# A change to a kernel

A Trainium2 kernel in raw Bass. Each change is traced through the code before it is run; then its result is given, and at the end why.

## The inputs

From the reference program:

~~~python
D_MODEL = 1024
BATCH = 1
SEQ = 256
DEPTH = 2
MEM_LEN = 256
RET_HEADS = 4
RET_DK = 64
RET_DV = 128
RET_CHUNK = 128
GLA_HEADS = 4
GLA_DK = 64
GLA_DV = 128
GLA_CHUNK = 64
GLA_GATE_RANK = 16
GLA_GATE_TAU = 16.0
XA_HEADS = 4
XA_DH = D_MODEL // XA_HEADS
D_FF = 2816
ROPE_BASE = 10000.0
EPS = 1e-6
RET_W = RET_HEADS * RET_DV
GLA_W = GLA_HEADS * GLA_DV
MIX_W = RET_W + GLA_W
IN_SIZES = (
    RET_HEADS * RET_DK,
    RET_HEADS * RET_DK,
    RET_W,
    RET_W,
    GLA_HEADS * GLA_DK,
    GLA_HEADS * GLA_DK,
    GLA_W,
    GLA_GATE_RANK,
    GLA_W,
)
IN_DIM = sum(IN_SIZES)
kernel_name = "hybrid_retention_gla_macaron_block"
_drawn_inputs = setup_inputs
def setup_inputs(seed: int = 0) -> dict:
    key = jax.random.key(seed)
    ks = iter(jax.random.split(key, 40))
    f32 = jnp.float32
    def w(shape, fan_in):
        return jax.random.normal(next(ks), (DEPTH,) + shape, f32) * (fan_in ** -0.5)
    def gain(shape):
        return 1.0 + 0.02 * jax.random.normal(next(ks), (DEPTH,) + shape, f32)
    x = jax.random.normal(next(ks), (BATCH, SEQ, D_MODEL), f32)
    mem = jax.random.normal(next(ks), (BATCH, MEM_LEN, D_MODEL), f32)
    offset = jax.random.randint(next(ks), (BATCH, 1), 0, 4096, dtype=jnp.int32)
    positions = offset + jnp.arange(SEQ, dtype=jnp.int32)[None, :]
    return {
        "x": x, "mem": mem, "positions": positions,
        "ffn1_pre_g": gain((D_MODEL,)),
        "ffn1_w_gate": w((D_MODEL, D_FF), D_MODEL),
        "ffn1_w_up": w((D_MODEL, D_FF), D_MODEL),
        "ffn1_w_down": w((D_FF, D_MODEL), D_FF),
        "ffn1_post_g": gain((D_MODEL,)),
        "mix_pre_g": gain((D_MODEL,)),
        "w_in": w((D_MODEL, IN_DIM), D_MODEL),
        "w_a2": w((GLA_GATE_RANK, GLA_HEADS * GLA_DK), GLA_GATE_RANK),
        "b_a2": 0.01 * jax.random.normal(next(ks), (DEPTH, GLA_HEADS * GLA_DK), f32),
        "ret_norm_g": gain((RET_HEADS, RET_DV)),
        "gla_norm_g": gain((GLA_HEADS, GLA_DV)),
        "w_out": w((MIX_W, D_MODEL), MIX_W),
        "mix_post_g": gain((D_MODEL,)),
        "xa_pre_g": gain((D_MODEL,)),
        "xa_mem_g": gain((D_MODEL,)),
        "xa_w_q": w((D_MODEL, D_MODEL), D_MODEL),
        "xa_w_kv": w((D_MODEL, 2 * D_MODEL), D_MODEL),
        "xa_w_o": w((D_MODEL, D_MODEL), D_MODEL),
        "xa_post_g": gain((D_MODEL,)),
        "ffn2_pre_g": gain((D_MODEL,)),
        "ffn2_w_gate": w((D_MODEL, D_FF), D_MODEL),
        "ffn2_w_up": w((D_MODEL, D_FF), D_MODEL),
        "ffn2_w_down": w((D_FF, D_MODEL), D_FF),
        "ffn2_post_g": gain((D_MODEL,)),
    }
def setup_inputs(seed=0):
    import zlib
    import numpy as np
    out = dict(_drawn_inputs(seed))
    spreads = {}
    factors = {'ffn1_post_g': 2.715,
     'b_a2': 8.0,
     'ret_norm_g': 3.924,
     'gla_norm_g': 3.749,
     'xa_pre_g': 3.251,
     'xa_post_g': 2.999,
     'ffn2_pre_g': 4.783,
     'ffn2_post_g': 6.955}
    for name, (base, spread) in spreads.items():
        noise = np.random.default_rng([zlib.crc32(name.encode()), seed]).standard_normal(out[name].shape)
        drawn = base * np.exp(spread * noise) if base else spread * noise
        out[name] = __import__('jax').numpy.asarray(drawn.astype(out[name].dtype))
    for name, factor in factors.items():
        out[name] = (out[name] * factor).astype(out[name].dtype)
    return out
~~~

## The kernel

This version passes the check below. Parts that the changes do not touch are left out, as marked.

~~~python
from contextlib import ExitStack
import numpy as np
import concourse.bass as bass
from concourse import mybir
F32 = mybir.dt.float32
F32R = mybir.dt.float32r
BF16 = mybir.dt.bfloat16
I32 = mybir.dt.int32
I8 = mybir.dt.int8
ALU = mybir.AluOpType
ACT = mybir.ActivationFunctionType
AX = mybir.AxisListType
ds = bass.ds
P = 128
LAYERS = 2
D = 1024
TOK = 256
TT = TOK // P
KD = D // P
COL = 512
F = 2816
FU = F // (COL // 2)
# ... lines 23 to 26 left out
RANK = 16
XH = 4
EPS = 1e-6
TAU = 16.0
G_FFN1, G_MIX, G_MEM, G_XA, G_FFN2, G_HEAD = range(6)
# ... lines 32 to 53 stand in the diff
C_FFN = (0, C_FFN2)
HALVES = 2 * N_CH
assert N_CH % 2 == 0
PAIRS = [c for f in range(2) for c in (C_FFN[f], C_FFN[f] + FU + 4)] + [C_IN, C_OUT, C_O]
Q_IN = FU + 2
# ... lines 59 to 65 left out
N_Q = Q_FFN[1] + FU + 2
# ... lines 67 to 72 left out
PASSES = 2 * N_CH + XH
XUSE = [(t, a) for t in range(TT) for a in range(2)]
T_USES = [("x", 0, 1, 0), ("x", 0, 1, 1)] + [("h", 0, j) for j in range(FU)]
T_USES += [("x", 1, t, a) for t, a in XUSE]
T_USES += [("gqk", 0), ("gqk", 1), ("rqk", 0), ("rqk", 1)]
T_USES += [("mix", t, a) for t, a in XUSE]
T_USES += [("mem", t, a) for t, a in XUSE]
# ... lines 80 to 82 left out
T_USES += [("h", 1, j) for j in range(FU)]
T_USES += [("x", 4, 0, 0), ("x", 4, 0, 1)]
N_T = len(T_USES)
assert N_T % 2 == 0
SPLIT_USES = [u for u in T_USES if u[0] in ("x", "h", "mix", "mem")]
N_TS = len(SPLIT_USES)
LEVELS = [128, 64, 32, 16, 8, 4, 2, 1]
M_USES = ["z", "diag", "lv0", "lv1", "lv2", "rj0", "lv3", "rj1", "lv4", "lv5", "ro", "lv6", "lv7", "go",
          "s0", "s1"]
N_M = len(M_USES)
POOL_STEPS = 50
def program(nc, a, out):
    ctx = ExitStack()
    with ctx:
        def sb(name, shape, dt=F32, stack=ctx):
            return stack.enter_context(nc.sbuf_tensor(name, shape, dt))
        def sem(name):
            return ctx.enter_context(nc.semaphore(name))
        raw = sb("raw", [P, 4, 4, COL])
        w_hi = sb("w_hi", [P, 4, 4, COL], F32R)
        w_lo = sb("w_lo", [P, 4, 4, COL], F32R)
        x = sb("x", [P, TT, D])
        xT_hi = sb("xT_hi", [P, KD, TOK], F32R)
        xT_lo = sb("xT_lo", [P, KD, TOK], F32R)
        yg = sb("yg", [P, TT, D])
# ... lines 108 to 115 left out
        gains = sb("gains", [P, LAYERS * N_GAINS * KD])
        w_a2 = sb("w_a2", [RANK, LAYERS, 256])
# ... lines 118 to 124 stand in the diff
        junk_x = sb("junk_x", [P, D], BF16)
        half_neg = sb("half_neg", [P, 8])
# ... lines 127 to 175 left out
        with ExitStack() as region:
# ... lines 177 to 179 left out
            mT_hi = sb("mT_hi", [P, KD, TOK], F32R, region)
            mT_lo = sb("mT_lo", [P, KD, TOK], F32R, region)
# ... lines 182 to 197 left out
        tb = [ctx.enter_context(nc.psum_tensor(f"tb{i}", [P, COL], F32)) for i in range(2)]
        mb = [ctx.enter_context(nc.psum_tensor(f"mb{i}", [P, COL], F32)) for i in range(2)]
# ... lines 200 to 207 left out
        s_hi = sem("w_hi_ready")
        s_lo = sem("w_lo_ready")
        s_half = sem("first_half_used")
        s_acc = sem("pass_done")
        s_accf = [sem(f"acc_free{i}") for i in range(4)]
        s_t = sem("transposed")
        s_thi = sem("transposed_hi_copied")
        s_tev = sem("transposed_evacuated")
        s_m = [sem(f"mixer_bank_done{i}") for i in range(2)]
        s_mf = [sem(f"mixer_bank_free{i}") for i in range(2)]
        s_ysq = sem("y_squared")
        s_xsq = sem("x_squared")
        s_rpost = sem("r_post_ready")
# ... lines 221 to 223 left out
        s_gated = sem("gate_scaled")
        s_pool = sem("pool_step")
# ... lines 226 to 232 stand in the diff
        s_rrow = sem("r_row_ready")
        s_lsig = sem("log_sigmoid_step")
# ... lines 235 to 252 left out
        def half_no(l, ci, h):
            return l * HALVES + 2 * ci + h
        def pieces(nk):
            return ((0, 2), (2, nk))
        def t_no(l, use):
            if use[0] == "x" and use[1:3] == (0, 0):
                return l * N_T + use[3]
            return l * N_T + T_USES.index(use) + 2
        def t_bank(use):
            return (use[3] if use[:3] == ("x", 0, 0) else T_USES.index(use)) % 2
        def ts_no(l, use):
# ... lines 264 to 269 stand in the diff
            if ci in PAIRS:
                at = 2 * t
            elif ci - 1 in PAIRS:
                at = 2 * t - 1
            else:
                at = t
            return l * PASSES + 2 * ci + at + (XH if ci >= C_O else 0) + 1
# ... lines 277 to 284 left out
        def gated_no(l, f, j, t, i=None):
            at = 2 * t + j if j < 2 else 2 * j + t
            return l * 4 * FU + f * 2 * FU + at + (0 if i is None else i * 4)
        def bank(q, t):
            return 2 * (q % 2) + t
        def other(l):
            return l * -1 + 1
        def weight_src(ci, h, l, j=None):
# ... lines 293 to 299 stand in the diff
            flat = w.rearrange("l c p k -> (l c) p k")
            src = flat[ds(lay * n_cols + col, 1), :, (k0 + h * nk) * COL:(k0 + h * nk + nk) * COL]
            return src.rearrange("o p k -> (o p) k"), nk
        block = ctx.enter_context(nc.Block())
        @block.sync
        def _(sp):
            def load(l, ci, j=None, extra=0, halves=(0, 1)):
                for h in halves:
                    slot = (2 * ci + h) % 4
                    src, nk = weight_src(ci, h, l, j)
                    if not isinstance(l, int):
                        sp.wait_ge(s_lo, 4 * half_no(l, ci, h) + 4 * extra - 12)
                    sp.dma_start(raw[:, slot, 0:nk, :].rearrange("p k n -> p (k n)"), src).then_inc(s_raw[slot], 16)
            def load_post_gain(l, phase):
# ... lines 314 to 317 left out
                sp.dma_start(post_gain[:, :], src.to_broadcast([P, D])).then_inc(s_gain, 16)
            sp.dma_start(ident[:, :], a["ident"]).then_inc(s_first, 16)
            sp.dma_start(x[:, 0, :], a["x"][0:P, :]).then_inc(s_x_in[0], 16)
            sp.dma_start(gains[:, :], a["gains"]).then_inc(s_first, 16)
# ... lines 322 to 324 left out
            for dst, name in ((decay[:, :, :, :].rearrange("p e r i -> p (e r i)"), "decay"),
# ... lines 326 to 328 left out
                sp.dma_start(dst, a[name]).then_inc(s_const, 16)
# ... lines 330 to 339 left out
            with sp.Fori(0, LAYERS) as l:
                ffn_loads(l, 0)
                for ci in range(C_IN, C_FFN2 + 2):
                    if ci == C_IN + 4:
                        load_post_gain(l, 1)
                    if ci == C_K:
                        sp.wait_ge(s_of, l * 4 + 4)
                        sp.dma_start(mem_t[:, :, :], a["mem"].rearrange("(t p) d -> p t d", p=P)).then_inc(s_mem, 16)
# ... lines 348 to 351 left out
                load(l, N_CH)
                load(l, N_CH + 1)
# ... lines 354 to 359 left out
        @block.tensor
        def _(pe):
            def wait_acc(l, q, t, extra=0):
                pe.wait_ge(s_accf[bank(q, t)], acc_uses(l, q) + extra)
            def wait_split(use, l):
                pe.wait_ge(s_tev, t_no(l, use) + 1)
            def three(o, st_hi, st_lo, mv_hi, mv_lo, first, last):
                pe.matmul(o, st_hi, mv_hi, start=first, stop=False)
                pe.matmul(o, st_hi, mv_lo, start=False, stop=False)
# ... lines 369 to 375 stand in the diff
                for h in range(2):
                    slot = (2 * ci + h) % 4
# ... lines 378 to 386 stand in the diff
                        sl = slice(t * P, t * P + P)
                        mm = three(o[:, :], src_hi[:, ks, sl], src_lo[:, ks, sl], w_hi[:, slot, k, :],
                                   w_lo[:, slot, k, :], first and h == 0 and k == 0, last and h == 1 and k == nk - 1)
                        if t == 1 and k == nk - 1 and h == 0:
# ... lines 391 to 394 left out
            def column_pass(l, ci, q, t, src_hi, src_lo):
                wait_acc(l, q, t)
                for mt in range(2):
                    c = (2 * t + mt) * P
# ... lines 399 to 406 stand in the diff
                        if t == 1 and mt == 1 and h == 0:
                            mm.then_inc(s_half, 1)
                mm.then_inc(s_acc, 1)
            def transposes(l, use, pieces, extra=0):
                n = t_no(l, use)
                if use[:3] != ("x", 0, 0):
                    pe.wait_ge(s_tev, n - 1 + extra)
                for (lo, w), src in pieces:
                    rows = src.shape[1]
                    mm = pe.transpose(tb[t_bank(use)][0:rows, lo:lo + w], src, ident[:, :])
                mm.then_inc(s_t, 1)
# ... lines 418 to 430 left out
            def pair(l, ci, q, src, k_src=(0, 0), first=(True, True), last=(True, True), wait_tile=None,
                     mids=None, before_k=None, before_last=None):
                for t in range(TT):
                    for n in range(2):
                        if t == 1 and n == 1 and before_last is not None:
                            before_last()
                        if n == 0 and wait_tile is not None:
# ... lines 438 to 440 left out
            def ffn(l, f):
                c0, q0, phase = C_FFN[f], Q_FFN[f], (0, 3)[f]
                def up(j, i=0):
# ... lines 444 to 447 left out
                pair(l, c0, (q0, q0 + 1), (xT_hi, xT_lo), wait_tile=lambda t: wait_x(l, phase, t),
# ... lines 449 to 455 left out
                for d, (n, k0, nk) in enumerate(DOWN[:4]):
                    for t in range(TT):
                        if n == 0 and k0 == 0 and t == 0:
                            wait_split(("h", f, FU - 2), l)
                        if n == 0 and k0 + 2 * nk == KF:
                            wait_split(("h", f, FU - 1), l)
# ... lines 462 to 467 left out
            def wait_m(l, use, e):
                pe.wait_ge(s_mf[e], m_no(l, use))
# ... lines 470 to 493 left out
            def mixer(l):
                def after(k):
                    if k == 1:
                        pe.wait_ge(s_gal, l + 1)
# ... lines 498 to 593 left out
                pair(l, C_IN, (Q_IN, Q_IN + 1), (xT_hi, xT_lo), wait_tile=lambda t: wait_x(l, 1, t),
# ... lines 595 to 605 left out
            def scores(l, h):
                bk = h % 2
                use = "s0" if h < 2 else "s1"
                wait_m(l, use, bk)
# ... lines 610 to 630 left out
            with pe.Fori(0, LAYERS) as l:
# ... lines 632 to 634 left out
                def mix_split(t):
                    def wait(ks):
                        if ks % 4 == 0:
                            wait_split(("mix", t, ks // 4), l)
# ... lines 639 to 642 left out
                wait_split(("mem", 1, 1), l)
# ... lines 644 to 668 left out
                chunk_pass(l, C_V + 1, Q_V + 1, 1, mT_hi, mT_lo)
# ... lines 670 to 679 left out
                pair(l, C_O, (Q_O, Q_O + 1), (xT_hi, xT_lo), before_k={0: head_split},
                     before_last=lambda: x_transposes(l, 3, 0))
                ffn(l, 1)
# ... lines 683 to 692 stand in the diff
                act.wait_ge(s_raw[slot], (l * (HALVES // 4) + x1 + (2 * ci + h) // 4 + 1) * 16)
                if h == 0:
                    act.wait_ge(s_half, l * N_CH + ci + x1 * 2)
                elif ci == 1:
# ... lines 697 to 719 stand in the diff
                if not (phase == 0 and t == 0):
                    act.wait_ge(s_xsq, l * 8 + 2 * phase + t)
# ... lines 722 to 738 left out
            def ffn(l, f):
# ... lines 740 to 743 left out
                def h_hi(j, i):
                    if i is None:
                        dst = hT_hi[:, 2 * j:2 * j + 2, :]
                    else:
                        dst = hT_hi[:, ds(i * 4 + 2 * j, 2), :]
                    t_hi(l, ("h", f, j), dst, extra=0 if i is None else i * 2)
                def tanh(j, t, i):
# ... lines 751 to 756 left out
                    else:
                        act.wait_ge(s_gated, l * 4 * FU + f * 2 * FU + 2 * j + t - 1 + x1 * 4)
                    act.activation(th[:, t, :], acc[(q0 + j) % 2][t][:, 0:256], ACT.Tanh,
                                   scale=r_half[:, t:t + 1]).then_inc(s_tanh, 1)
                def up(j, i=None):
# ... lines 762 to 791 left out
            def exp_decay(l, n):
                act.wait_ge(s_tmp, l * 8 + n + 1)
                act.activation(dec[n % 2], dec[n % 2], ACT.Exp, scale=1.0 / TAU).then_inc(s_dec, 1)
            def head_outputs(l, use, g):
                for t in range(TT):
                    act.wait_ge(s_m[t], m_no(l, use) + 1)
# ... lines 798 to 801 left out
                    act.activation(o_sb[:, t, g * COL:(g + 1) * COL], mb[t][:, :], ACT.Copy).then_inc(s_mf[t], 1)
            def mixer(l):
                def project(c, t, dst, scale):
                    wait_pass(l, Q_IN + c, t)
                    act.activation(dst, acc[(Q_IN + c) % 2][t][:, :], ACT.Copy,
                                   scale=scale[:, t:t + 1]).then_inc(s_accf[bank(Q_IN + c, t)], 1)
                def gate_tanh(c, t):
                    wait_pass(l, Q_IN + c, t)
                    g = c - 4
                    act.activation(gate[:, t, g * COL:(g + 1) * COL], acc[(Q_IN + c) % 2][t][:, :], ACT.Tanh,
                                   scale=r_half[:, t:t + 1]).then_inc(s_gtanh, 1)
                def split_after(k):
                    ci = C_IN + k // 2
                    if k % 2 == 0:
# ... lines 816 to 823 stand in the diff
                act.wait_ge(s_rpre, l * 8 + 2 + 0 + 1)
                project(0, 0, gqk[:, 0, :], r_pre)
# ... lines 826 to 834 left out
                act.activation(lg, lg, ACT.Exp, scale=-1.0).then_inc(s_lsig, 1)
# ... lines 836 to 847 left out
                project(3, 0, v_tok[:, 0, 0:COL], r_pre)
                split_after(6)
                exp_decay(l, 5)
                project(3, 1, v_tok[:, 1, 0:COL], r_pre)
# ... lines 852 to 859 left out
                head_outputs(l, "go", 1)
                gate_tanh(5, 0)
# ... lines 862 to 868 stand in the diff
                mix_hi(1)
# ... lines 870 to 876 stand in the diff
                    if t == 1:
                        act.wait_ge(s_msq, l * 2 + 1)
# ... lines 879 to 893 left out
            def attention(l):
                def copy_out(q, t, dst):
                    wait_pass(l, q, t)
                    act.activation(dst, acc[q % 2][t][:, :], ACT.Copy).then_inc(s_accf[bank(q, t)], 1)
# ... lines 898 to 910 left out
                def exp_scores(h):
                    act.wait_ge(s_nb, l * XH + h + 1)
                    for t in range(TT):
                        ins = act.activation(pr[:, h, t, :], mb[h % 2][:, t * TOK:(t + 1) * TOK], ACT.Exp,
                                             bias=nbias[:, h, t:t + 1], scale=r_16[:, t:t + 1],
                                             accum_out=rsum[:, h, t:t + 1])
                    ins.then_inc(s_mf[h % 2], 1)
                def head_hi(h):
                    q = Q_AV + h // 2
                    wait_pass(l, q, h % 2)
                    act.activation(xT_hi[:, 2 * h:2 * h + 2, :], acc[q % 2][h % 2][:, :], ACT.Copy).then_inc(s_ohi, 1)
# ... lines 922 to 933 left out
                copy_out(Q_V + 1, 1, vx[:, 1, COL:2 * COL])
# ... lines 935 to 944 left out
            act.activation(cos_t[:, :, :], carg[:, :, :], ACT.Sin).then_inc(s_trig, 1)
            act.wait_ge(s_first, 32)
# ... lines 947 to 956 stand in the diff
                ffn(l, 0)
                mixer(l)
                mix_out(l)
                attention(l)
                ffn(l, 1)
# ... lines 962 to 989 stand in the diff
                if len(dst.shape) == 3:
                    src = src.rearrange("p (k n) -> p k n", k=dst.shape[1])
                dve.tensor_copy(dst, src).then_inc(s_tev, 1)
# ... lines 993 to 999 stand in the diff
                dve.wait_ge(s_ysq, y_no(l, phase, n, t) + 1)
                dve.tensor_tensor(yg[:, t, n * COL:(n + 1) * COL], acc[q % 2][t][:, :],
                                  post_gain[:, n * COL:(n + 1) * COL], ALU.mult).then_inc(s_accf[bank(q, t)], 1)
            def x_update(l, phase, q, t):
                dve.wait_ge(s_rpost, l * 8 + 2 * phase + t + 1)
                dve.wait_ge(s_accf[bank(q, t)], acc_uses(l, q) + 1)
                for n in range(2):
                    s = slice(n * COL, (n + 1) * COL)
                    dve.scalar_tensor_tensor(x[:, t, s], yg[:, t, s], r_post[:, t:t + 1], x[:, t, s],
                                             ALU.mult, ALU.add).then_inc(s_x, 1)
            def boundary(l, phase, q, ci):
                y_gain(l, phase, q, 1, 0)
                x_update(l, phase, q, 0)
                split_lo(l, ci + 1, 0)
# ... lines 1014 to 1020 left out
            def ffn(l, f):
# ... lines 1022 to 1030 left out
                def gated(j, t, i):
# ... lines 1032 to 1036 left out
                    dve.scalar_tensor_tensor(gt[:, t, :], th[:, t, :], 1.0, b[:, 0:256], ALU.add,
                                             ALU.mult).then_inc(s_gated, 1)
                    dve.wait_ge(s_gated, base)
                    dve.scalar_tensor_tensor(h_tok[:, j % 2, t, :], gt[:, t, :], c_half[:, t:t + 1], b[:, 256:512],
                                             ALU.mult, ALU.mult).then_inc(s_accf[bank(q0 + j, t)], 1)
                def up(j, i=None):
# ... lines 1043 to 1072 left out
            def mixer(l):
# ... lines 1074 to 1079 left out
                def level_out(n):
                    b = LEVELS[n]
                    for e in range(2):
# ... lines 1083 to 1088 left out
                        dst = pg[:, e].rearrange("p c (g two b) -> p c g two b", two=2, b=b)[:, :, :, 1, :]
# ... lines 1090 to 1093 left out
                        dve.copy_predicated(dst, msk, src).then_inc(s_mf[e], 1)
                def retention_mask(j):
                    for e in range(2):
                        dve.wait_ge(s_m[e], m_no(l, f"rj{j}") + 1)
                        w = TOK if j == 0 else P
                        dst = (pr0, pr1)[j][:, e]
                        dve.tensor_tensor(dst, mb[e][:, 0:2 * w].rearrange("p (r i) -> p r i", r=2),
                                          decay[:, e, :, 0:w], ALU.mult).then_inc(s_mf[e], 1)
                def head_squares(use, g):
                    for t in range(TT):
                        dve.wait_ge(s_mf[t], m_no(l, use) + 1)
# ... lines 1105 to 1107 left out
                def gate_z(c, t):
                    g = c - 4
                    dve.wait_ge(s_gtanh, l * 4 + 2 * g + t + 1)
                    s = gate[:, t, g * COL:(g + 1) * COL]
                    dve.scalar_tensor_tensor(s, s, 1.0, acc[(Q_IN + c) % 2][t][:, :], ALU.add,
                                             ALU.mult).then_inc(s_accf[bank(Q_IN + c, t)], 1)
                def mixed(c, t):
                    g = c - 4
                    q = Q_IN + c
                    dve.wait_ge(s_accf[bank(q, t)], acc_uses(l, q) + 1)
# ... lines 1118 to 1131 stand in the diff
                dve.wait_ge(s_rrow, l + 1)
                dve.tensor_tensor(gaT[:, :], mb[0][0:RANK, 0:TOK], r_row, ALU.mult).then_inc(s_mf[0], 1)
                split_lo(l, C_IN + 2, 1)
                dve.wait_ge(s_m[1], m_no(l, "z") + 1)
                dve.tensor_tensor(zb, mb[1][:, :].rearrange("p (r i) -> p r i", r=2),
                                  b_a2[:, ds(l * 2, 2)].unsqueeze(2).to_broadcast([P, 2, TOK]),
# ... lines 1138 to 1141 left out
                dve.scalar_tensor_tensor(zb, zb, 0.0, lg, ALU.min, ALU.subtract).then_inc(s_la, 1)
                dve.wait_ge(s_la, l + 1)
                for r in range(2):
                    for t in range(TT):
                        tile = slice(t * P, (t + 1) * P)
                        dve.tensor_tensor_scan(cum[:, r, tile], ones[:, :], zb[:, r, tile], 0.0,
                                               ALU.mult, ALU.add).then_inc(s_cum, 1)
                for e in range(2):
                    dve.wait_ge(s_m[e], m_no(l, "diag") + 1)
                    dve.tensor_tensor(pg[:, e], mb[e][:, :].rearrange("p (c i) -> p c i", c=4),
                                      ident[:, :].unsqueeze(1).to_broadcast([P, 4, P]), ALU.mult).then_inc(s_mf[e], 1)
# ... lines 1153 to 1176 left out
                    mixed(4, t)
                gate_z(5, 0)
                mixed(5, 0)
                split_after(10)
# ... lines 1181 to 1187 stand in the diff
                split_after(11)
                mix_lo(1)
                split_lo(l, C_OUT + 1, 1)
# ... lines 1191 to 1197 stand in the diff
                    dve.tensor_scalar(mem_t[:, t, :], mem_t[:, t, :], r_mem[:, t:t + 1], None,
                                      ALU.mult).then_inc(s_memn, 1)
                y_gain(l, 1, Q_OUT, 0, 0)
                mem_lo(l, 0)
                y_gain(l, 1, Q_OUT + 1, 1, 0)
                x_update(l, 1, Q_OUT + 1, 0)
                split_lo(l, C_OUT + 2, 0)
                mem_lo(l, 1)
                y_gain(l, 1, Q_OUT, 0, 1)
                split_lo(l, C_OUT + 2, 1)
                y_gain(l, 1, Q_OUT + 1, 1, 1)
                x_update(l, 1, Q_OUT + 1, 1)
                split_lo(l, C_K + 1, 0)
            def attention(l):
                x_lo(l, 2, 0)
                split_lo(l, C_K + 1, 1)
                x_lo(l, 2, 1)
                split_lo(l, C_Q, 0)
                split_lo(l, C_Q, 1)
                split_lo(l, C_Q + 1, 0)
# ... lines 1218 to 1224 left out
                def bias(h):
# ... lines 1226 to 1230 left out
                    dve.tensor_tensor(nbias[:, h, :], smax[:, h, :], n_16[:, :], ALU.mult).then_inc(s_nb, 1)
                def normalise(h):
# ... lines 1233 to 1235 left out
                    for t in range(TT):
                        ins = dve.tensor_scalar(pr[:, h, t, :], pr[:, h, t, :], rinv[:, h, t:t + 1], None,
                                                ALU.mult)
                    ins.then_inc(s_p, 1)
                def p_copy(h):
                    t_copy(l, ("p", h), pT[h])
                def head_lo(h):
# ... lines 1243 to 1245 left out
                    dve.tensor_tensor(xT_lo[s], acc[q % 2][h % 2][:, :].rearrange("p (k i) -> p k i", k=2),
                                      xT_hi[s].bitcast(F32), ALU.subtract).then_inc(s_accf[bank(q, h % 2)], 1)
# ... lines 1248 to 1279 left out
            def setup(ins):
                n_set[0] += 1
                ins.then_inc(s_setup, 1)
# ... lines 1283 to 1293 left out
            setup(dve.tensor_scalar(flat(turns), flat(ang), 1.0 / two_pi, None, ALU.mult))
            setup(dve.tensor_scalar(flat(turns), flat(turns), magic, None, ALU.add))
            setup(dve.tensor_scalar(flat(turns), flat(turns), -magic, None, ALU.add))
            setup(dve.scalar_tensor_tensor(flat(rest[0]), flat(turns), -c1, flat(ang), ALU.mult, ALU.add))
            setup(dve.scalar_tensor_tensor(flat(rest[1]), flat(turns), -c2, flat(rest[0]), ALU.mult, ALU.add))
            setup(dve.scalar_tensor_tensor(flat(rest[2]), flat(turns), -c3, flat(rest[1]), ALU.mult, ALU.add))
            setup(dve.tensor_scalar(flat(rest[3]), flat(rest[2]), 3.1415925, -3.1415925, ALU.min, ALU.max))
            setup(dve.scalar_tensor_tensor(flat(absr), flat(rest[3]), -1.0, flat(rest[3]), ALU.mult, ALU.max))
            setup(dve.tensor_scalar(flat(carg), flat(absr), -1.0, float(np.pi / 2), ALU.mult, ALU.add))
            dve.wait_ge(s_trig, 2)
            dve.tensor_copy(rope_c[:, :, 0:32], cos_t[:, :, :])
            dve.tensor_copy(rope_c[:, :, 32:64], cos_t[:, :, :])
            dve.tensor_scalar(rope_s[:, :, 0:32], sin_t[:, :, :], -1.0, None, ALU.mult)
# ... lines 1307 to 1318 stand in the diff
                ffn(l, 0)
                mixer(l)
# ... lines 1321 to 1324 left out
        def _(pool):
# ... lines 1326 to 1333 left out
            def then(ins):
                ins.then_inc(s_pool, 1)
                steps.n += 1
                pool.wait_ge(s_pool, steps.value())
            def post(l, phase, t):
                scale = 4.0 if phase in (0, 3) else 1.0
# ... lines 1340 to 1345 left out
            def pre(l, phase, t):
# ... lines 1347 to 1356 left out
                pool.tensor_tensor(c_half[:, c], r_half[:, c], r_pre[:, c], ALU.mult).then_inc(s_rpre, 1)
            def rope(l, t):
# ... lines 1359 to 1366 left out
                for half in range(2):
                    o, i = slice(32 * half, 32 * half + 32), slice(32 - 32 * half, 64 - 32 * half)
                    ins = pool.tensor_tensor(rb[:, :, o], z[:, :, i],
# ... lines 1370 to 1374 left out
            def exponents(l, n):
# ... lines 1376 to 1388 left out
                pool.tensor_tensor(eb[:, :, 1, :], cb[:, :, 1, :], ref, ALU.subtract).then_inc(s_tmp, 1)
            def decayed(l, n):
# ... lines 1391 to 1398 left out
                pool.tensor_tensor(o[:, :, 1, :], q[:, :, 1, :], d[:, :, 1, :], ALU.mult).then_inc(s_av, 1)
            def heads(l, g):
# ... lines 1401 to 1408 left out
                for t in range(TT):
                    o = o_sb[:, t, g * COL:(g + 1) * COL].rearrange("p (h d) -> p h d", h=HEADS)
                    pool.tensor_tensor(o, o, f_head[:, t, 4 * g:4 * g + 4].unsqueeze(2).to_broadcast([P, HEADS, DV]),
                                       ALU.mult).then_inc(s_of, 1)
# ... lines 1413 to 1418 left out
            def mixer(l):
                pre(l, 1, 1)
                pool.tensor_copy(w_a2_l[:, :], w_a2[:, ds(l, 1), :].rearrange("r o n -> r (o n)")).then_inc(s_a2, 1)
# ... lines 1422 to 1424 left out
                pool.wait_ge(s_tev, t_no(l, ("gqk", 1)) + 1)
# ... lines 1426 to 1485 left out
def layouts(i):
    def rows(w):
        lay, k, n = w.shape
# ... lines 1489 to 1498 left out
    gains = np.stack(by_row, axis=1).reshape(LAYERS, N_GAINS, KD, P).transpose(3, 0, 1, 2)
# ... lines 1500 to 1525 left out
~~~

## The check

Each version is built for the chip and then run in the instruction-level simulator with its race detector on. The run must end, and the outputs must be finite and agree with the reference within bounds. A version can fail by a data race, a semaphore race, a deadlock, NaN or inf, wrong values, a read of memory that it has not written, or a refusal by the build. The simulator fills memory that was never written with NaN and refuses most reads of bytes that still belong to an earlier tile.

## Change 1, to the kernel above

~~~diff
--- before.py
+++ after.py
@@ -32,22 +32,21 @@
 N_GAINS = 6
 DOWN = [(n, k, min(8, KF - k) // 2) for n in range(2) for k in range(0, KF, 8)]
 def ffn_chunks(f):
-    gain = (G_FFN1, G_FFN2)[f]
-    up = [(f"gu{f}", j, 0, 4, gain) for j in range(FU)]
-    return up + [(f"down{f}", n, k, nk, None) for n, k, nk in DOWN]
+    up = [(f"gu{f}", j, 0, 4) for j in range(FU)]
+    return up + [(f"down{f}", n, k, nk) for n, k, nk in DOWN]
 CHUNKS = ffn_chunks(0)
 C_IN = len(CHUNKS)
-CHUNKS += [("in", c, 0, 4, G_MIX) for c in range(6)]
+CHUNKS += [("in", c, 0, 4) for c in range(6)]
 C_OUT = len(CHUNKS)
-CHUNKS += [("out", c, 0, 4, G_HEAD) for c in range(2)]
+CHUNKS += [("out", c, 0, 4) for c in range(2)]
 C_K = len(CHUNKS)
-CHUNKS += [("kv", c, 0, 4, G_MEM) for c in range(2)]
+CHUNKS += [("kv", c, 0, 4) for c in range(2)]
 C_Q = len(CHUNKS)
-CHUNKS += [("q", c, 0, 4, G_XA) for c in range(2)]
+CHUNKS += [("q", c, 0, 4) for c in range(2)]
 C_V = len(CHUNKS)
-CHUNKS += [("kv", 2 + c, 0, 4, G_MEM) for c in range(2)]
+CHUNKS += [("kv", 2 + c, 0, 4) for c in range(2)]
 C_O = len(CHUNKS)
-CHUNKS += [("o", c, 0, 4, None) for c in range(2)]
+CHUNKS += [("o", c, 0, 4) for c in range(2)]
 C_FFN2 = len(CHUNKS)
 CHUNKS += ffn_chunks(1)
 N_CH = len(CHUNKS)
@@ -118,7 +117,6 @@
         w_a2_l = sb("w_a2_l", [RANK, 256])
         b_a2 = sb("b_a2", [P, LAYERS * 2])
         w_ga = sb("w_ga", [P, LAYERS, KD, RANK])
-        w_ga_s = sb("w_ga_s", [P, KD, RANK])
         w_ga_hi = sb("w_ga_hi", [P, KD, RANK], F32R)
         w_ga_lo = sb("w_ga_lo", [P, KD, RANK], F32R)
         junk_y = sb("junk_y", [P, COL], BF16)
@@ -226,7 +224,6 @@
         s_setup = sem("setup_step")
         s_trig = sem("sin_cos_ready")
         s_rope_t = sem("rope_table_ready")
-        s_gas = sem("w_ga_scaled")
         s_gah = sem("w_ga_hi_ready")
         s_gal = sem("w_ga_lo_ready")
         s_a2 = sem("w_a2_ready")
@@ -264,6 +261,12 @@
             if use[0] == "x" and use[1:3] == (0, 0):
                 return l * N_TS + use[3]
             return l * N_TS + SPLIT_USES.index(use) + 2
+        def x_gain(l, phase):
+            return (l, (G_FFN1, G_MIX, G_XA, G_FFN2)[phase]) if phase < 4 else (other(l), G_FFN1)
+        def gain_col(g, k):
+            lay, kind = g
+            at = lay * (N_GAINS * KD) + kind * KD + k
+            return slice(at, at + 1) if isinstance(at, int) else ds(at, 1)
         def m_no(l, use):
             return l * N_M + M_USES.index(use) + 1
         def chunk_pass_no(l, ci, t):
@@ -293,7 +296,7 @@
             lay = l
             if ci >= N_CH:
                 ci, lay = ci - N_CH, other(l)
-            name, col, k0, nk, _ = CHUNKS[ci]
+            name, col, k0, nk = CHUNKS[ci]
             w = a[name]
             col = col if j is None else j
             n_cols = w.shape[1]
@@ -369,7 +372,7 @@
                 return pe.matmul(o, st_lo, mv_hi, start=False, stop=last)
             def token_pass(l, ci, q, t, src_hi, src_lo, k_src=0, first=True, last=True, x_ci=0, x_q=0,
                            mid=None, before_k=None):
-                nk, gained = CHUNKS[ci % N_CH][3], CHUNKS[ci % N_CH][4] is not None
+                nk = CHUNKS[ci % N_CH][3]
                 if first:
                     wait_acc(l, q, t, x_q)
                 o = acc[q % 2][t]
@@ -378,9 +381,8 @@
                     if h == 1 and mid is not None:
                         mid()
                     for k in range(nk):
-                        if t == 0 and (gained or k in (0, 2)):
-                            step = k + 1 if gained else k + 2
-                            pe.wait_ge(s_lo, 4 * half_no(l, ci, h) + 4 * x_ci + step)
+                        if t == 0 and k in (0, 2):
+                            pe.wait_ge(s_lo, 4 * half_no(l, ci, h) + 4 * x_ci + k + 2)
                         ks = k_src + h * nk + k
                         if before_k is not None:
                             before_k(ks)
@@ -399,8 +401,8 @@
                     for h in range(2):
                         slot = (2 * ci + h) % 4
                         for k in range(4):
-                            if t == 0 and mt == 0:
-                                pe.wait_ge(s_lo, 4 * half_no(l, ci, h) + k + 1)
+                            if t == 0 and mt == 0 and k in (0, 2):
+                                pe.wait_ge(s_lo, 4 * half_no(l, ci, h) + k + 2)
                             mm = three(acc[q % 2][t][:, mt * 256:mt * 256 + 256], w_hi[:, slot, k, c:c + P],
                                        w_lo[:, slot, k, c:c + P], src_hi[:, 4 * h + k, :], src_lo[:, 4 * h + k, :],
                                        h == 0 and k == 0, h == 1 and k == 3)
@@ -683,10 +685,7 @@
         @block.scalar
         def _(act):
             def split_hi(l, ci, h, i=None):
-                lay = l
-                if ci >= N_CH:
-                    lay = other(l)
-                _, _, _, nk, gain = CHUNKS[ci % N_CH]
+                nk = CHUNKS[ci % N_CH][3]
                 slot = (2 * ci + h) % 4
                 x4 = 0 if i is None else i * 4
                 x1 = 0 if i is None else i
@@ -697,23 +696,23 @@
                     act.wait_ge(s_acc, l * PASSES + 1)
                 else:
                     act.wait_ge(s_acc, chunk_pass_no(l, ci - 2, 1) + 1 + x4)
-                if gain is None:
-                    for a, b in pieces(nk):
-                        act.activation(w_hi[:, slot, a:b, :], raw[:, slot, a:b, :], ACT.Copy).then_inc(s_hi, 2)
-                    return
-                act.nop(nofuse=True)
-                for k in range(nk):
-                    g = lay * (N_GAINS * KD) + gain * KD + h * nk + k
-                    act.activation(w_hi[:, slot, k, :], raw[:, slot, k, :], ACT.Copy,
-                                   scale=gains[:, ds(g, 1)]).then_inc(s_hi, 1)
+                for a, b in pieces(nk):
+                    act.activation(w_hi[:, slot, a:b, :], raw[:, slot, a:b, :], ACT.Copy).then_inc(s_hi, 2)
             def wait_pass(l, q, t, i=0):
                 act.wait_ge(s_acc, pass_no(l, q, t) + 1 + i * 4)
-            def t_hi(l, use, dst, cols=COL, extra=0):
+            def t_hi(l, use, dst, extra=0):
                 act.wait_ge(s_t, t_no(l, use) + 1 + extra)
-                act.activation(dst, tb[t_bank(use)][:, 0:cols], ACT.Copy).then_inc(s_thi, 1)
+                act.activation(dst, tb[t_bank(use)][:, :], ACT.Copy).then_inc(s_thi, 4)
+            def gained_hi(l, use, g, k0, dst):
+                act.wait_ge(s_t, t_no(l, use) + 1)
+                act.nop(nofuse=True)
+                for k in range(4):
+                    act.activation(dst[:, k, :], tb[t_bank(use)][:, k * P:(k + 1) * P], ACT.Copy,
+                                   scale=gains[:, gain_col(g, k0 + k)]).then_inc(s_thi, 1)
             def x_hi(l, phase, t):
                 for g in range(2):
-                    t_hi(l, ("x", phase, t, g), xT_hi[:, 4 * g:4 * g + 4, t * P:(t + 1) * P])
+                    gained_hi(l, ("x", phase, t, g), x_gain(l, phase), 4 * g,
+                              xT_hi[:, 4 * g:4 * g + 4, t * P:(t + 1) * P])
             def x_square(l, phase, t):
                 for half in range(2):
                     act.wait_ge(s_x, l * 16 + 4 * phase + 2 * t + half + 1)
@@ -816,8 +815,8 @@
                         split_hi(l, ci + 1, 1)
                     else:
                         split_hi(l, ci + 2, 0)
-                act.wait_ge(s_gas, l + 1)
-                act.activation(w_ga_hi[:, :, :], w_ga_s[:, :, :], ACT.Copy).then_inc(s_gah, 1)
+                act.activation(w_ga_hi[:, :, :], w_ga[:, ds(l, 1), :, :].rearrange("p o k n -> p (o k) n"),
+                               ACT.Copy).then_inc(s_gah, 1)
                 split_hi(l, C_IN + 1, 1)
                 x_hi(l, 1, 1)
                 x_square(l, 1, 1)
@@ -862,7 +861,7 @@
                 split_after(10)
                 def mix_hi(t):
                     for g in range(2):
-                        t_hi(l, ("mix", t, g), xT_hi[:, 4 * g:4 * g + 4, t * P:(t + 1) * P])
+                        gained_hi(l, ("mix", t, g), (l, G_HEAD), 4 * g, xT_hi[:, 4 * g:4 * g + 4, t * P:(t + 1) * P])
                 mix_hi(0)
                 gate_tanh(5, 1)
                 split_after(11)
@@ -870,7 +869,7 @@
                 split_hi(l, C_OUT + 1, 1)
             def mem_hi(l, t):
                 for g in range(2):
-                    t_hi(l, ("mem", t, g), mT_hi[:, 4 * g:4 * g + 4, t * P:(t + 1) * P])
+                    gained_hi(l, ("mem", t, g), (l, G_MEM), 4 * g, mT_hi[:, 4 * g:4 * g + 4, t * P:(t + 1) * P])
             def mix_out(l):
                 act.wait_ge(s_mem, l * 16 + 16)
                 for t in range(TT):
@@ -947,10 +946,8 @@
             x_hi(0, 0, 0)
             for h in range(2):
                 act.wait_ge(s_raw[h], 16)
-                for k in range(4):
-                    g = G_FFN1 * KD + 4 * h + k
-                    act.activation(w_hi[:, h, k, :], raw[:, h, k, :], ACT.Copy,
-                                   scale=gains[:, g:g + 1]).then_inc(s_hi, 1)
+                for k0, k1 in pieces(4):
+                    act.activation(w_hi[:, h, k0:k1, :], raw[:, h, k0:k1, :], ACT.Copy).then_inc(s_hi, 2)
             x_square(0, 0, 0)
             split_hi(0, 1, 0)
             with act.Fori(0, LAYERS) as l:
@@ -962,28 +959,24 @@
         @block.vector
         def _(dve):
             def split_lo(l, ci, h, i=None):
-                lay = l
-                if ci >= N_CH:
-                    lay = other(l)
-                _, _, _, nk, gain = CHUNKS[ci % N_CH]
+                nk = CHUNKS[ci % N_CH][3]
                 slot = (2 * ci + h) % 4
                 before = 4 * half_no(l, ci, h) + (0 if i is None else i * 16)
-                if gain is None:
-                    for a, b in pieces(nk):
-                        dve.wait_ge(s_hi, before + a + 2)
-                        dve.tensor_tensor(w_lo[:, slot, a:b, :], raw[:, slot, a:b, :],
-                                          w_hi[:, slot, a:b, :].bitcast(F32), ALU.subtract).then_inc(s_lo, 2)
-                    return
-                for k in range(nk):
-                    dve.wait_ge(s_hi, before + k + 1)
-                    g = lay * (N_GAINS * KD) + gain * KD + h * nk + k
-                    dve.scalar_tensor_tensor(w_lo[:, slot, k, :], raw[:, slot, k, :], gains[:, ds(g, 1)],
-                                             w_hi[:, slot, k, :].bitcast(F32), ALU.mult,
-                                             ALU.subtract).then_inc(s_lo, 1)
+                for a, b in pieces(nk):
+                    dve.wait_ge(s_hi, before + a + 2)
+                    dve.tensor_tensor(w_lo[:, slot, a:b, :], raw[:, slot, a:b, :],
+                                      w_hi[:, slot, a:b, :].bitcast(F32), ALU.subtract).then_inc(s_lo, 2)
             def t_lo(l, use, dst, hi, extra_t=0, extra_s=0):
-                dve.wait_ge(s_thi, ts_no(l, use) + 1 + extra_s)
+                dve.wait_ge(s_thi, 4 * ts_no(l, use) + 4 + 4 * extra_s)
                 dve.tensor_tensor(dst, tb[t_bank(use)][:, :].rearrange("p (k n) -> p k n", k=dst.shape[1]),
                                   hi.bitcast(F32), ALU.subtract).then_inc(s_tev, 1)
+            def gained_lo(l, use, g, k0, dst, hi):
+                for k in range(4):
+                    dve.wait_ge(s_thi, 4 * ts_no(l, use) + k + 1)
+                    ins = dve.scalar_tensor_tensor(dst[:, k, :], tb[t_bank(use)][:, k * P:(k + 1) * P],
+                                                   gains[:, gain_col(g, k0 + k)], hi[:, k, :].bitcast(F32),
+                                                   ALU.mult, ALU.subtract)
+                ins.then_inc(s_tev, 1)
             def t_copy(l, use, dst, rows=P, cols=COL):
                 dve.wait_ge(s_t, t_no(l, use) + 1)
                 src = tb[t_bank(use)][0:rows, 0:cols]
@@ -993,7 +986,7 @@
             def x_lo(l, phase, t):
                 for g in range(2):
                     s = (slice(None), slice(4 * g, 4 * g + 4), slice(t * P, (t + 1) * P))
-                    t_lo(l, ("x", phase, t, g), xT_lo[s], xT_hi[s])
+                    gained_lo(l, ("x", phase, t, g), x_gain(l, phase), 4 * g, xT_lo[s], xT_hi[s])
             def y_gain(l, phase, q, n, t):
                 if n == 0 and t == 0:
                     dve.wait_ge(s_gain, (l * 4 + phase + 1) * 16)
@@ -1118,14 +1111,11 @@
                     dve.wait_ge(s_of, l * 4 + 2 * g + t + 1)
                     s = (slice(None), t, slice(g * COL, (g + 1) * COL))
                     dve.tensor_tensor(o_sb[s], o_sb[s], gate[s], ALU.mult).then_inc(s_mixed, 1)
-                g_mix = gains[:, ds(l * (N_GAINS * KD) + G_MIX * KD, KD)].unsqueeze(2).to_broadcast([P, KD, RANK])
-                dve.tensor_tensor(w_ga_s[:, :, :], w_ga[:, ds(l, 1), :, :].rearrange("p o k n -> p (o k) n"), g_mix,
-                                  ALU.mult).then_inc(s_gas, 1)
                 split_lo(l, C_IN + 1, 1)
                 x_lo(l, 1, 1)
                 dve.wait_ge(s_gah, l + 1)
-                dve.tensor_tensor(w_ga_lo[:, :, :], w_ga_s[:, :, :], w_ga_hi[:, :, :].bitcast(F32),
-                                  ALU.subtract).then_inc(s_gal, 1)
+                dve.tensor_tensor(w_ga_lo[:, :, :], w_ga[:, ds(l, 1), :, :].rearrange("p o k n -> p (o k) n"),
+                                  w_ga_hi[:, :, :].bitcast(F32), ALU.subtract).then_inc(s_gal, 1)
                 split_lo(l, C_IN + 2, 0)
                 dve.wait_ge(s_m[0], m_no(l, "z") + 1)
                 dve.tensor_copy(r_row, mb[0][0:RANK, TOK:2 * TOK]).then_inc(s_rrow, 1)
@@ -1181,7 +1171,7 @@
                 def mix_lo(t):
                     for g in range(2):
                         s = (slice(None), slice(4 * g, 4 * g + 4), slice(t * P, (t + 1) * P))
-                        t_lo(l, ("mix", t, g), xT_lo[s], xT_hi[s])
+                        gained_lo(l, ("mix", t, g), (l, G_HEAD), 4 * g, xT_lo[s], xT_hi[s])
                 mix_lo(0)
                 gate_z(5, 1)
                 mixed(5, 1)
@@ -1191,7 +1181,7 @@
             def mem_lo(l, t):
                 for g in range(2):
                     s = (slice(None), slice(4 * g, 4 * g + 4), slice(t * P, (t + 1) * P))
-                    t_lo(l, ("mem", t, g), mT_lo[s], mT_hi[s])
+                    gained_lo(l, ("mem", t, g), (l, G_MEM), 4 * g, mT_lo[s], mT_hi[s])
             def mix_out(l):
                 for t in range(TT):
                     dve.wait_ge(s_rmem, l * 2 + t + 1)
@@ -1307,12 +1297,8 @@
             dve.tensor_copy(rope_s[:, :, 32:64], sin_t[:, :, :]).then_inc(s_rope_t, 1)
             dve.wait_ge(s_first, 32)
             x_lo(0, 0, 0)
-            for h in range(2):
-                for k in range(4):
-                    dve.wait_ge(s_hi, 4 * h + k + 1)
-                    g = G_FFN1 * KD + 4 * h + k
-                    dve.scalar_tensor_tensor(w_lo[:, h, k, :], raw[:, h, k, :], gains[:, g:g + 1],
-                                             w_hi[:, h, k, :].bitcast(F32), ALU.mult, ALU.subtract).then_inc(s_lo, 1)
+            split_lo(0, 0, 0)
+            split_lo(0, 0, 1)
             split_lo(0, 1, 0)
             dve.wait_ge(s_const, 16 * 5)
             with dve.Fori(0, LAYERS) as l:
~~~

### Trace

1. Hunks in order.
- `CHUNKS` entries drop the gain field.
- `w_ga_s` and `s_gas` go.
- `x_gain` and `gain_col` are new.
- `weight_src` unpacks four fields.
- `token_pass` and `column_pass` wait on `s_lo` only at k 0 and 2.
- `split_hi` becomes plain piece copies with `s_hi` +2.
- `t_hi` adds 4 to `s_thi`. `gained_hi` is new: four ScalarE reads of a `tb` bank, +1 each.
- `x_hi`, `mix_hi` and `mem_hi` use it. `w_ga_hi` is read from `w_ga`.
- The ScalarE prologue copies pieces.
- `split_lo` mirrors `split_hi`; `t_lo` waits on multiples of 4; `gained_lo` is new.
- `x_lo`, `mix_lo` and `mem_lo` use it. The `w_ga_s` product goes, and the VectorE prologue calls `split_lo`.

2. Weight counts. Each half gives `pieces(nk)`: nk=4 gives (0,2),(2,4), and nk=3 (the down chunk at k=16 of 22) gives (0,2),(2,3). Both add 2+2=4 to `s_hi` and `s_lo`. VectorE waits for `before + 2`, then `before + 4`. TensorE waits for +2 at k=0 and +4 at k=2, which cover k 0..1 and 2..3. The sync queue's `- 12` wait still means that half n-4 is complete. In the prologue, halves 0 and 1 reach 4 and 8, and `split_lo(0,0,1)` waits for 6 and 8. The counts agree.

3. Algebra. The gain per feature moves from weight rows to the transposed activation, whose partition is the feature within tile k.
- `gains` is transposed to (P, layer, kind, KD). The old column was `lay*48 + gain*8 + h*nk + k`; the new one is `lay*48 + kind*8 + 4g + k`, the same feature.
- Phases 0, 1, 2 and 3 take FFN1, MIX, XA and FFN2. Phase 4 prepares the next layer's tile 0 and takes `other(l)`, FFN1.
- `mem` takes MEM, which serves both kv pairs, and `mix` takes HEAD.
- The o chunks had gain None, and their activation comes through `head_hi`, which is unscaled.
- The down chunks use h, unscaled through `t_hi`.
- `w_ga` multiplies the phase 1 activation, which now carries MIX, so dropping `w_ga_s` keeps the product.
The values close.

4. Is `gains` present at the first read? The ident and gains DMAs each add 16 to `s_first`. VectorE has `dve.wait_ge(s_first, 32)` before `x_lo(0, 0, 0)`. ScalarE has `act.wait_ge(s_first, 32)` before `x_hi(0, 0, 0)`. Both precede the new operand reads.

5. Does ScalarE's direct read of `w_ga` lose its order with the DMA? The removed `act.wait_ge(s_gas, l + 1)` supplied it. By then ScalarE has passed `ffn(l, 0)`, where it waits on `s_gated`. VectorE raises that after `dve.wait_ge(s_const, 16 * 5)`. Which DMA loads `w_ga` is left out, but the old VectorE read relied on the same point. In layer 1, writing `w_ga_hi` comes after the layer 1 FFN waits, long after the layer 0 readers. Nothing fails here.

6. `s_thi` counts. Each split use adds 4, either at once or as 1+1+1+1. `t_lo` waits for `4*ts_no + 4 + 4*extra_s`. The first use, ("x",0,0,0), has ts 0: `gained_lo` waits for 1,2,3,4. The next waits for 5..8. In layer 1 the base is 4·N_TS, in step with the increments. ScalarE is the only printed incrementer. The `h_lo` call lines are left out; they are unchanged, and the factor of 4 is inside `t_lo`.

7. Operand forms. `scale=gains[:, ...]` is a [P,1] fp32 pointer with an fp32 PSUM input and an SBUF output. VectorE's `scalar_tensor_tensor` takes one PSUM tensor, one SBUF tensor and one SBUF scalar, so the one-PSUM-input rule holds. The integer and register forms of `gain_col` both give one column. Every slice is 128 wide. No refusal appears.

8. Does the single `s_tev` increment on the fourth `gained_lo` instruction cover all four? The Trainium skill's PSUM page states that VectorE's queue is strict FIFO, and the increment fires on the last instruction's completion. TensorE reads `xT_lo` and reuses `tb` only after `s_tev`. The first three have gone ahead in the same pipe, and the printed `normalise` has the same form.

9. What do ScalarE and VectorE do in the `tb` bank between these counts? A tile is [P, 512] fp32, 2048 bytes, exactly one bank. For ("x",0,0,0), `tb[0]`:
- ScalarE k=0 reads columns 0..127 and sets `s_thi`=1.
- ScalarE k=1 reads columns 128..255 with no wait in front.
- VectorE passes `wait_ge(s_thi, 1)` and reads columns 0..127 of the same bank on all four quadrants.
ScalarE k=1 and VectorE k=0 are unordered. So are k=2 with k=1, and k=3 with k=2. The columns are disjoint and both only read, so is that harmless? The Trainium skill's PSUM page says no: ScalarE read with VectorE read on one bank and quadrant raises `PSUM_COLLISION`, disjoint columns included, and readers get wrong data.

10. Was it ordered before? The old `t_hi` was one activation over the whole bank with a single increment, and `t_lo` waited for it, so ScalarE had left the bank. The printed accumulator paths also order the two engines: `y_gain` waits for `s_ysq` and `gate_z` for `s_gtanh`. The h path through `t_lo` stays safe, with all 4 added at the end.

11. Can timing save it? By the skill's errata table, a 128-column PSUM read costs ScalarE about (172+128)/1.2 = 250 ns and VectorE (120+128)/0.96 = 258 ns. Right after increment 1, ScalarE starts k=1 and VectorE, if idle, starts k=0, so they overlap for most of their length. If VectorE arrives late, with `s_thi` already at 4, that use is clean. The pattern repeats for every x, mix and mem use, so some overlap is nearly sure.

12. Weighing. Weight counts, gain algebra, `w_ga` order and operand rules hold, and no wait lacks its increments. The one fault is the per-quarter handover inside a `tb` bank, first possible at `x_hi(0,0,0)` against `x_lo(0,0,0)`. The forecast is a PSUM bank conflict between ScalarE and VectorE. The doubt is whether the detector counts two reads of disjoint columns; if it does not, nothing else found would stop the version.

Verdict before the run: it fails with a data race (chance of passing: 42 in 100).

### Result

The version failed with a data race.

~~~text
PsumBankConflict: PSUM bank conflict (core 0): DVE READ(tb0) and the earlier Activation READ(tb0) both use PSUM bank 4, partitions 0-31, and nothing orders them: the earlier instruction is Activation instruction #8 and engine DVE is only synchronized with Activation instructions through #5.
Prior Instruction I-4960 : ACT Activation out=[dt.float32r@xT_hi_set+768:[[2048, 128], [1, 128]]] in=[dt.float32@tb0_set+384:[[512, 128], [1, 128]], 0, dt.float32@gains_set+3:[[96, 128], [1, 1]], 0] func=ActivationFunctionType.Copy  update:S[transposed_hi_copied]++1
Current Instruction I-6810 : DVE TensorScalarPtr wait:S[transposed_hi_copied]>=1 out=[dt.float32r@xT_lo_set:[[2048, 128], [1, 128]]] in=[dt.float32@tb0_set:[[512, 128], [1, 128]], dt.float32@gains_set:[[96, 128], [1, 1]], dt.float32@xT_hi_set:[[2048, 128], [1, 128]]] op0=AluOpType.mult reverse0=False op1=AluOpType.subtract reverse1=False apply_transpose=False is_tensor_scalar_addr=False is_scalar_tensor_tensor=True is_tensor_tensor_scan=False negate_second_output=False 
~~~

## Trying a fix

Step 9 found this. In `tb0`, Activation #8 is quarter k=3 (`tb0_set+384`, `gains_set+3`); DVE k=0 waits only for `transposed_hi_copied>=1`, synchronized through #5. The repair must wait for all four counts before DVE's first read; `gained_lo` serves x, mix and mem.

~~~diff
--- before.py
+++ after.py
@@ -972,6 +972,6 @@
                                   hi.bitcast(F32), ALU.subtract).then_inc(s_tev, 1)
             def gained_lo(l, use, g, k0, dst, hi):
+                dve.wait_ge(s_thi, 4 * ts_no(l, use) + 4)
                 for k in range(4):
-                    dve.wait_ge(s_thi, 4 * ts_no(l, use) + k + 1)
                     ins = dve.scalar_tensor_tensor(dst[:, k, :], tb[t_bank(use)][:, k * P:(k + 1) * P],
                                                    gains[:, gain_col(g, k0 + k)], hi[:, k, :].bitcast(F32),
~~~

`gained_hi` adds four counts, so the new target is the old k=3 target and comes after ScalarE's last read of the bank. ScalarE's four reads need only `s_t`, so no wait cycle arises. TensorE still waits for `s_tev`. The remaining risk is a fault that the early stop hid, such as the direct `w_ga` read or a left-out user of `s_thi`; the traced counts and algebra make that the smaller chance. Chance of passing: 86 in 100.

The patched version passed the check.

The run confirms that waiting for all four `s_thi` counts removes the conflict and that no second fault was hidden in the check; the patched version was not run on a chip. The patch cures the fault: VectorE's first read now follows ScalarE's last read of the bank. It gives up only the overlap of quarters within one bank, which was the fault itself. No other printed place needs it.

## Why change 1 failed

The rule comes from the message and from the Trainium skill's PSUM page: no two engines may touch one bank and quadrant together, reads against reads included, even at disjoint columns. Before the change, one activation over the whole bank preceded the increment that `t_lo` awaited.

A chip would be harmed too whenever the reads overlap: the skill page measured PSUM_COLLISION and mostly wrong data for such read pairs on trn2 (this kernel: not run).

The trace in hindsight. Step 9 decided it, with step 10 giving the earlier protection. Step 9 names only neighbouring pairs, such as "ScalarE k=1 and VectorE k=0"; the wait for 1 leaves ScalarE's k=1, 2 and 3 all unordered with VectorE's k=0. The first result settles the doubt in step 12: the checker does count two reads of disjoint columns. The checker reported the missing order; it did not need the overlap in time that step 11 estimates. Step 5 rests on left-out load lines. The patched version keeps the direct `w_ga` read and the single `s_tev` increment of step 8, and it passed, so neither was a second fault in this check.

To carry over. When one whole-bank PSUM read is cut into slices with a semaphore step for each, check that no access of a second engine can meet a slice that the first has still to read: no two of TensorE, ScalarE and VectorE may access one bank and quadrant at the same time, two reads and disjoint columns included. Here a wait for the last slice gives that order.
